# Softmax over the diagonal of each batch's x times y transposed

A Trainium2 kernel in Tile, and a series of changes to it. Each change is traced through the code, then its result is given.

The kernel works in eight steps, each loading 32 rows of 512 elements per partition into `xs[t % 2]` and `ys`; four steps fill the 128 columns of one half's `diag` tile, with each batch spread over 32 partitions. In the first seven steps VectorE multiplies the rows, and VectorE and ScalarE share the row sums (at `t` = 4 VectorE makes them all), while the last step uses fused `dot` calls that start as pieces of the load arrive. The last row of the last step is cut in two: its first partial sum is put in the extra column of `xs[1]` and joins the second through the extra column of `ys`, which holds 1.0. The second half's exponentials use a maximum over its first 96 columns, and the exact version is stored instead under `tc.If` when the sum of those exponentials grows too large. The code issues DMAs and engine work without explicit semaphores, so the order comes from the tracked reads and writes of the tiles.

## The reference

~~~python
import numpy as np
def setup_inputs():
    B, N, D = 8, 4096, 512
    return {
        "x": np.random.randn(B, N, D).astype(np.float32),
        "y": np.random.randn(B, N, D).astype(np.float32),
    }
def reference(x, y):
    gram = np.matmul(x, y.transpose(0, 2, 1))
    diag = np.diagonal(gram, axis1=1, axis2=2)
    diag = diag - diag.max(axis=-1, keepdims=True)
    exp = np.exp(diag)
    return (exp / exp.sum(axis=-1, keepdims=True)).astype(np.float32)
import numpy as _np_drawn
_drawn = setup_inputs
def setup_inputs():
    _np_drawn.random.seed(257031952)
    return _drawn()
~~~

## The kernel

This version passes the check below.

~~~python
from contextlib import ExitStack
import concourse.bass as bass
import concourse.tile as tile
from concourse import bass_utils, mybir
from concourse import bass_isa
from concourse._compat import with_exitstack
@with_exitstack
def kernel_body(
    ctx: ExitStack,
    tc: tile.TileContext,
    x: bass.AP,
    y: bass.AP,
    out: bass.AP,
):
    nc = tc.nc
    ctx.enter_context(tc.manual_schedule())
    f32 = mybir.dt.float32
    Alu = mybir.AluOpType
    Act = mybir.ActivationFunctionType
    X = mybir.AxisListType.X
    B, N, D = x.shape
    P = nc.NUM_PARTITIONS
    G = 32
    Q = P // G
    C = N // G
    R = 32
    K = 6
    W = 2
    F = 17
    V = 9
    L = 320
    EXPONENT, TOP = 0x7F800000, 0x71000000
    S = B // Q * (C // R)
    xv = x.rearrange("(s b) (j c) d -> s (b j) c d", b=Q, j=G)
    yv = y.rearrange("(s b) (j c) d -> s (b j) c d", b=Q, j=G)
    ov = out.rearrange("(s b) (j c) -> s (b j) c", b=Q, j=G)
    big = ctx.enter_context(tc.tile_pool(name="big", bufs=1))
    small = ctx.enter_context(tc.tile_pool(name="small", bufs=1))
    xs = [big.tile([P, R * D + i], f32, name=f"xs{i}") for i in range(2)]
    ys = big.tile([P, R * D + 1], f32, name="ys")
    side = big.tile([P, K * D], f32, name="side")
    diag = [small.tile([P, C + i], f32, name=f"diag{i}") for i in range(B // Q)]
    res = [small.tile([P, C], f32, name=f"res{i}") for i in range(B // Q)]
    got = small.tile([P, W + R - V], f32, name="got")
    def column(name):
        return small.tile([P, 1], f32, name=name)
    whole = small.tile([1, 1], f32, name="whole")
    def columns(t, r0, n):
        c0 = t % (C // R) * R + r0
        return slice(c0, c0 + n)
    def rows(tile_, r0, n):
        return tile_[:, r0 * D : (r0 + n) * D].rearrange("p (r d) -> p r d", d=D)
    def dots_of(t, r0, n):
        return diag[t * R // C][:, columns(t, r0, n)]
    def load(tile_, view, t, r0, n):
        nc.sync.dma_start(out=rows(tile_, r0, n), in_=view[t * R // C, :, columns(t, r0, n), :])
    def load_x(t, r0, n):
        load(xs[t % 2], xv, t, r0, n)
    def load_y(t, r0, n):
        load(ys, yv, t, r0, n)
    def products(t, r0, n, yt):
        xt = rows(xs[t % 2], r0, n)
        nc.vector.tensor_tensor(out=xt, in0=xt, in1=yt, op=Alu.mult)
    def sums(t, r0, n):
        nc.vector.tensor_reduce(out=dots_of(t, r0, n), in_=rows(xs[t % 2], r0, n), axis=X, op=Alu.add)
    def sums_act(t, r0, n, got):
        for r in range(n):
            row = xs[t % 2][:, (r0 + r) * D : (r0 + r + 1) * D]
            nc.scalar.activation(out=row, in_=row, func=Act.Copy, accum_out=got[:, r : r + 1])
    def dot(t, e0, n, got):
        xt = xs[t % 2][:, e0 : e0 + n]
        nc.vector.scalar_tensor_tensor(
            out=xt, in0=xt, scalar=1.0, in1=ys[:, e0 : e0 + n], op0=Alu.mult, op1=Alu.mult, accum_out=got
        )
    def over_quadrant(name, column, op, negate=False):
        got = small.tile([P, 1], f32, name=name)
        nc.vector.tensor_reduce(
            out=got, in_=column.to_broadcast([P, G]), axis=X, op=op, negate=negate, apply_transpose=True
        )
        return got
    def largest(out, d):
        nc.vector.tensor_reduce(out=out, in_=d, axis=X, op=Alu.max)
    def exps(i, d):
        mxp = small.tile([P, 1], f32, name=f"mxp{i}")
        largest(mxp, d)
        nmx = over_quadrant(f"nmx{i}", mxp, Alu.max, negate=True)
        sump = small.tile([P, 1], f32, name=f"sump{i}")
        nc.scalar.activation(out=res[i], in_=diag[i][:, :C], func=Act.Exp, bias=nmx, scale=1.0, accum_out=sump)
        return sump
    def normalize(i, sump):
        total = over_quadrant(f"sum{i}", sump, Alu.add)
        rc = small.tile([P, 1], f32, name=f"rc{i}")
        nc.vector.reciprocal(out=rc, in_=total)
        nc.vector.tensor_single_scalar(out=res[i], in_=res[i], scalar=rc, op=Alu.mult)
    nc.vector.addr_align(128, offset=0, max_nops=0)
    nc.scalar.addr_align(128, offset=0, max_nops=0)
    for _ in range(5):
        nc.sync.drain()
    nc.vector.memset(ys[:, R * D : R * D + 1], 1.0)
    for t in range(S - 2):
        if t == 0:
            load_x(t, 0, 2)
        load_x(t, 2 if t == 0 else 0, R - 2 if t == 0 else R)
        load_y(t, 0, R)
        nc.scalar.activation(out=side, in_=ys[:, (R - K) * D : R * D], func=Act.Copy)
        if t == C // R:
            normalize(0, sump)
        products(t, 0, R - K, rows(ys, 0, R - K))
        products(t, R - K, K, rows(side, 0, K))
        w = 0 if t == C // R else W
        sums(t, 0, R - w)
        sums_act(t, R - w, w, got if t == S - 3 else dots_of(t, R - w, w))
        if t == C // R - 1:
            sump = exps(0, diag[0])
    t = S - 2
    load_x(t, 0, R)
    for r0, n in ((0, F), (F, R - F)):
        load_y(t, r0, n)
        products(t, r0, n, rows(ys, r0, n))
    sums(t, R - V, V)
    sums_act(t, 0, R - V, got[:, W:])
    c0 = columns(t, 0, R).start
    nc.vector.tensor_copy(out=diag[1][:, c0 - W : c0 + R - V], in_=got)
    t += 1
    H = C - R
    largest(diag[1][:, C:], diag[1][:, :H])
    nm0 = over_quadrant("nm0", diag[1][:, C:], Alu.max, negate=True)
    x1, y1, done = 0, 0, 0
    for n, m in ((15, F), (8, 8), (5, 4), (2, 2)):
        for tile_, view, r0, k in ((xs[t % 2], xv, x1, n), (ys, yv, y1, m)):
            load(tile_, view, t, r0, k)
            if tile_ is ys:
                y1 += m
            else:
                x1 += n
            while done < min(x1, y1):
                dot(t, done * D, D, dots_of(t, done, 1))
                done += 1
    E = R * D
    cut = E - L
    tail = xv[t * R // C].rearrange("p c d -> p (c d)")
    o = columns(t, 0, R).start * D
    nc.sync.dma_start(out=xs[t % 2][:, x1 * D : cut], in_=tail[:, o + x1 * D : o + cut])
    load_y(t, y1, R - y1)
    nc.sync.dma_start(out=xs[t % 2][:, cut:E], in_=tail[:, o + cut : o + E])
    for p, n in ((0, G), (G, G), (2 * G, G), (3 * G, G)):
        nc.sync.dma_start(out=ov[0, p : p + n, :], in_=res[0][p : p + n, :])
    dot(t, (R - 2) * D, D, dots_of(t, R - 2, 1))
    dot(t, (R - 1) * D, D - L, xs[t % 2][:, E:])
    dot(t, cut, L + 1, dots_of(t, R - 1, 1))
    sump = column("sump1")
    nc.scalar.activation(out=res[1], in_=diag[1][:, :C], func=Act.Exp, bias=nm0, scale=1.0, accum_out=sump)
    mxp = column("mxp1")
    largest(mxp, diag[1][:, H:])
    nc.gpsimd.tensor_reduce(out=whole, in_=sump, axis=mybir.AxisListType.C, op=Alu.add)
    normalize(1, sump)
    nc.scalar.dma_start(out=ov[1], in_=res[1])
    nmx = over_quadrant("nmx1", mxp, Alu.max, negate=True)
    sumx = column("sumx")
    resx = small.tile([P, C], f32, name="resx")
    nc.scalar.activation(out=resx, in_=diag[1][:, :C], func=Act.Exp, bias=nmx, scale=1.0, accum_out=sumx)
    totalx = over_quadrant("totalx", sumx, Alu.add)
    rcx = column("rcx")
    nc.vector.reciprocal(out=rcx, in_=totalx)
    nc.vector.tensor_single_scalar(out=resx, in_=resx, scalar=rcx, op=Alu.mult)
    bits = nc.values_load(whole.bitcast(mybir.dt.int32), engines=(mybir.EngineType.SP,))
    with tc.If((bits & EXPONENT) >= TOP):
        nc.sync.dma_start(out=ov[1], in_=resx)
_INS = ['x', 'y']
_OUTS = [((8, 4096), 'float32')]
def kernel(**inputs):
    import numpy as _np
    import concourse.bacc as _bacc
    import concourse.tile as _tile
    from concourse import mybir as _mybir
    from concourse.bass_utils import run_bass_kernel_spmd as _run
    nc = _bacc.Bacc("TRN2", target_bir_lowering=False, num_devices=1)
    arrays, args = {}, []
    for name in _INS:
        a = _np.ascontiguousarray(inputs[name])
        if a.dtype.kind in "iu":
            a = a.astype(_np.int64)
        arrays[f"in_{name}_dram"] = a
        args.append(nc.dram_tensor(f"in_{name}_dram", a.shape, _mybir.dt.from_np(a.dtype), kind="ExternalInput").ap())
    for i, (shape, dtype) in enumerate(_OUTS):
        dt = _mybir.dt.from_np(_np.dtype(dtype))
        args.append(nc.dram_tensor(f"out_{i}_dram", shape, dt, kind="ExternalOutput").ap())
    with _tile.TileContext(nc) as tc:
        kernel_body(tc, *args)
    r = _run(nc, [arrays], core_ids=[0])
    got = tuple(r.results[0][f"out_{i}_dram"] for i in range(len(_OUTS)))
    return got[0]
~~~

## The check

Each version is built for the chip and then run in the instruction-level simulator with its race detector on. The run must end, and the outputs must be finite and agree with the reference within bounds. A version can fail by a data race (a PSUM bank conflict among them), a semaphore race, a deadlock, NaN or inf, wrong values, a read of memory that it has not written, or a refusal by the build. The simulator fills memory that was never written with NaN and refuses most reads of bytes that still belong to an earlier tile. Tile gives a tile its slot at its first write; tiles of one tag take their slots in the order in which the code first writes them, while other ready work may be reordered; a deadlock over slots is found when the kernel is built.

## Change 1, to the kernel above

~~~diff
--- before.py
+++ after.py
@@ -27,7 +27,7 @@
     K = 6
     W = 2
     F = 17
-    V = 9
+    V = 8
     L = 320
     EXPONENT, TOP = 0x7F800000, 0x71000000
     S = B // Q * (C // R)
@@ -41,9 +41,10 @@
     side = big.tile([P, K * D], f32, name="side")
     diag = [small.tile([P, C + i], f32, name=f"diag{i}") for i in range(B // Q)]
     res = [small.tile([P, C], f32, name=f"res{i}") for i in range(B // Q)]
-    got = small.tile([P, W + R - V], f32, name="got")
     def column(name):
         return small.tile([P, 1], f32, name=name)
+    parts = small.tile([P, 5], f32, name="parts")
+    others = column("others")
     whole = small.tile([1, 1], f32, name="whole")
     def columns(t, r0, n):
         c0 = t % (C // R) * R + r0
@@ -63,10 +64,10 @@
         nc.vector.tensor_tensor(out=xt, in0=xt, in1=yt, op=Alu.mult)
     def sums(t, r0, n):
         nc.vector.tensor_reduce(out=dots_of(t, r0, n), in_=rows(xs[t % 2], r0, n), axis=X, op=Alu.add)
-    def sums_act(t, r0, n, got):
-        for r in range(n):
-            row = xs[t % 2][:, (r0 + r) * D : (r0 + r + 1) * D]
-            nc.scalar.activation(out=row, in_=row, func=Act.Copy, accum_out=got[:, r : r + 1])
+    def sums_act(t, r0, n):
+        for r in range(r0, r0 + n):
+            row = xs[t % 2][:, r * D : (r + 1) * D]
+            nc.scalar.activation(out=row, in_=row, func=Act.Copy, accum_out=dots_of(t, r, 1))
     def dot(t, e0, n, got):
         xt = xs[t % 2][:, e0 : e0 + n]
         nc.vector.scalar_tensor_tensor(
@@ -107,9 +108,8 @@
             normalize(0, sump)
         products(t, 0, R - K, rows(ys, 0, R - K))
         products(t, R - K, K, rows(side, 0, K))
-        w = 0 if t == C // R else W
-        sums(t, 0, R - w)
-        sums_act(t, R - w, w, got if t == S - 3 else dots_of(t, R - w, w))
+        sums(t, 0, R - W)
+        sums_act(t, R - W, W)
         if t == C // R - 1:
             sump = exps(0, diag[0])
     t = S - 2
@@ -118,15 +118,19 @@
         load_y(t, r0, n)
         products(t, r0, n, rows(ys, r0, n))
     sums(t, R - V, V)
-    sums_act(t, 0, R - V, got[:, W:])
-    c0 = columns(t, 0, R).start
-    nc.vector.tensor_copy(out=diag[1][:, c0 - W : c0 + R - V], in_=got)
+    sums_act(t, 0, R - V)
     t += 1
     H = C - R
     largest(diag[1][:, C:], diag[1][:, :H])
     nm0 = over_quadrant("nm0", diag[1][:, C:], Alu.max, negate=True)
+    nc.vector.memset(ys[:, R * D : R * D + 1], 1.0)
+    def exps_ahead(c0, c1, part):
+        nc.scalar.activation(
+            out=res[1][:, c0:c1], in_=diag[1][:, c0:c1], func=Act.Exp, bias=nm0, scale=1.0, accum_out=part
+        )
+    exps_ahead(0, H, parts[:, 0:1])
     x1, y1, done = 0, 0, 0
-    for n, m in ((15, F), (8, 8), (5, 4), (2, 2)):
+    for i, (n, m) in enumerate(((15, F), (8, 8), (5, 4), (2, 2))):
         for tile_, view, r0, k in ((xs[t % 2], xv, x1, n), (ys, yv, y1, m)):
             load(tile_, view, t, r0, k)
             if tile_ is ys:
@@ -146,12 +150,15 @@
     for p, n in ((0, G), (G, G), (2 * G, G), (3 * G, G)):
         nc.sync.dma_start(out=ov[0, p : p + n, :], in_=res[0][p : p + n, :])
     dot(t, (R - 2) * D, D, dots_of(t, R - 2, 1))
+    exps_ahead(C - 4, C - 1, parts[:, 4:5])
+    nc.scalar.activation(out=parts, in_=parts, func=Act.Copy, accum_out=others)
     dot(t, (R - 1) * D, D - L, xs[t % 2][:, E:])
     dot(t, cut, L + 1, dots_of(t, R - 1, 1))
-    sump = column("sump1")
-    nc.scalar.activation(out=res[1], in_=diag[1][:, :C], func=Act.Exp, bias=nm0, scale=1.0, accum_out=sump)
+    exps_ahead(C - 1, C, None)
     mxp = column("mxp1")
     largest(mxp, diag[1][:, H:])
+    sump = column("sump1")
+    nc.vector.tensor_tensor(out=sump, in0=res[1][:, C - 1 :], in1=others, op=Alu.add)
     nc.gpsimd.tensor_reduce(out=whole, in_=sump, axis=mybir.AxisListType.C, op=Alu.add)
     normalize(1, sump)
     nc.scalar.dma_start(out=ov[1], in_=res[1])
~~~

The change sums all of `sums_act`'s rows straight into `diag`, computes the last half's exponentials in pieces through `exps_ahead`, and adds `parts` into `others` early. Two things are to be checked: whether every column of `parts` is written before the `Act.Copy` that sums it, and whether every column of `res[1]` holds its exponential before `normalize(1, sump)` scales it.

`parts` is `[P, 5]`. Its slices are passed as `accum_out` by two calls: `exps_ahead(0, H, parts[:, 0:1])` ahead of the load loop and `exps_ahead(C - 4, C - 1, parts[:, 4:5])` behind it, which write columns 0 and 4. The loop now counts `i`, but its body consists of `load` and `dot` calls, whose targets are `xs`, `ys` and `diag[1]`. Then `nc.scalar.activation(out=parts, in_=parts, func=Act.Copy, accum_out=others)` reads all five columns. Columns 1, 2 and 3 have never been written.

With `H` = 96 and `C` = 128, the three `exps_ahead` calls fill columns 0 to 95, 124 to 126 and 127 of `res[1]`. Columns 96 to 123 are empty when `normalize(1, sump)` multiplies all 128, which is a second fault. It is met later: the multiply needs `rc`, `rc` needs the total of `sump`, and `sump` adds `others`, the output of the Copy. The read of `parts` comes first, and on a chip it would add leftover bytes to the denominator.

Verdict: it reads memory that it has not written, or goes out of bounds.

Result: the version read memory that it had not written, or went out of bounds.

~~~text
RuntimeError: Attempt to read data for sbuf tensor parts_71 (id: 14) accessed memory that's partially uninitialized
~~~

## Change 2, to the kernel above

~~~diff
--- before.py
+++ after.py
@@ -27,7 +27,7 @@
     K = 6
     W = 2
     F = 17
-    V = 9
+    V = 8
     L = 320
     EXPONENT, TOP = 0x7F800000, 0x71000000
     S = B // Q * (C // R)
@@ -41,9 +41,10 @@
     side = big.tile([P, K * D], f32, name="side")
     diag = [small.tile([P, C + i], f32, name=f"diag{i}") for i in range(B // Q)]
     res = [small.tile([P, C], f32, name=f"res{i}") for i in range(B // Q)]
-    got = small.tile([P, W + R - V], f32, name="got")
     def column(name):
         return small.tile([P, 1], f32, name=name)
+    parts = small.tile([P, 5], f32, name="parts")
+    others = column("others")
     whole = small.tile([1, 1], f32, name="whole")
     def columns(t, r0, n):
         c0 = t % (C // R) * R + r0
@@ -63,10 +64,10 @@
         nc.vector.tensor_tensor(out=xt, in0=xt, in1=yt, op=Alu.mult)
     def sums(t, r0, n):
         nc.vector.tensor_reduce(out=dots_of(t, r0, n), in_=rows(xs[t % 2], r0, n), axis=X, op=Alu.add)
-    def sums_act(t, r0, n, got):
-        for r in range(n):
-            row = xs[t % 2][:, (r0 + r) * D : (r0 + r + 1) * D]
-            nc.scalar.activation(out=row, in_=row, func=Act.Copy, accum_out=got[:, r : r + 1])
+    def sums_act(t, r0, n):
+        for r in range(r0, r0 + n):
+            row = xs[t % 2][:, r * D : (r + 1) * D]
+            nc.scalar.activation(out=row, in_=row, func=Act.Copy, accum_out=dots_of(t, r, 1))
     def dot(t, e0, n, got):
         xt = xs[t % 2][:, e0 : e0 + n]
         nc.vector.scalar_tensor_tensor(
@@ -96,7 +97,6 @@
     nc.scalar.addr_align(128, offset=0, max_nops=0)
     for _ in range(5):
         nc.sync.drain()
-    nc.vector.memset(ys[:, R * D : R * D + 1], 1.0)
     for t in range(S - 2):
         if t == 0:
             load_x(t, 0, 2)
@@ -107,9 +107,8 @@
             normalize(0, sump)
         products(t, 0, R - K, rows(ys, 0, R - K))
         products(t, R - K, K, rows(side, 0, K))
-        w = 0 if t == C // R else W
-        sums(t, 0, R - w)
-        sums_act(t, R - w, w, got if t == S - 3 else dots_of(t, R - w, w))
+        sums(t, 0, R - W)
+        sums_act(t, R - W, W)
         if t == C // R - 1:
             sump = exps(0, diag[0])
     t = S - 2
@@ -118,15 +117,19 @@
         load_y(t, r0, n)
         products(t, r0, n, rows(ys, r0, n))
     sums(t, R - V, V)
-    sums_act(t, 0, R - V, got[:, W:])
-    c0 = columns(t, 0, R).start
-    nc.vector.tensor_copy(out=diag[1][:, c0 - W : c0 + R - V], in_=got)
+    sums_act(t, 0, R - V)
     t += 1
     H = C - R
     largest(diag[1][:, C:], diag[1][:, :H])
     nm0 = over_quadrant("nm0", diag[1][:, C:], Alu.max, negate=True)
+    nc.vector.memset(ys[:, R * D : R * D + 1], 1.0)
+    def exps_ahead(c0, c1, part):
+        nc.scalar.activation(
+            out=res[1][:, c0:c1], in_=diag[1][:, c0:c1], func=Act.Exp, bias=nm0, scale=1.0, accum_out=part
+        )
+    exps_ahead(0, H, parts[:, 0:1])
     x1, y1, done = 0, 0, 0
-    for n, m in ((15, F), (8, 8), (5, 4), (2, 2)):
+    for i, (n, m) in enumerate(((15, F), (8, 8), (5, 4), (2, 2))):
         for tile_, view, r0, k in ((xs[t % 2], xv, x1, n), (ys, yv, y1, m)):
             load(tile_, view, t, r0, k)
             if tile_ is ys:
@@ -136,6 +139,8 @@
             while done < min(x1, y1):
                 dot(t, done * D, D, dots_of(t, done, 1))
                 done += 1
+        if i < 3:
+            exps_ahead(H + x1 - n, H + x1, parts[:, i + 1 : i + 2])
     E = R * D
     cut = E - L
     tail = xv[t * R // C].rearrange("p c d -> p (c d)")
@@ -146,12 +151,15 @@
     for p, n in ((0, G), (G, G), (2 * G, G), (3 * G, G)):
         nc.sync.dma_start(out=ov[0, p : p + n, :], in_=res[0][p : p + n, :])
     dot(t, (R - 2) * D, D, dots_of(t, R - 2, 1))
+    exps_ahead(C - 4, C - 1, parts[:, 4:5])
+    nc.scalar.activation(out=parts, in_=parts, func=Act.Copy, accum_out=others)
     dot(t, (R - 1) * D, D - L, xs[t % 2][:, E:])
     dot(t, cut, L + 1, dots_of(t, R - 1, 1))
-    sump = column("sump1")
-    nc.scalar.activation(out=res[1], in_=diag[1][:, :C], func=Act.Exp, bias=nm0, scale=1.0, accum_out=sump)
+    exps_ahead(C - 1, C, None)
     mxp = column("mxp1")
     largest(mxp, diag[1][:, H:])
+    sump = column("sump1")
+    nc.vector.tensor_tensor(out=sump, in0=res[1][:, C - 1 :], in1=others, op=Alu.add)
     nc.gpsimd.tensor_reduce(out=whole, in_=sump, axis=mybir.AxisListType.C, op=Alu.add)
     normalize(1, sump)
     nc.scalar.dma_start(out=ov[1], in_=res[1])
~~~

The change writes `sums_act` results directly into `diag`, moves the memset of `ys`'s extra column later, and computes the final exponentials piecewise with `exps_ahead`. Two things are to be checked: whether the memset of `ys[:, R * D : R * D + 1]` precedes the last `dot`'s read, and whether the `exps_ahead` ranges cover `res[1]` and `parts` completely, each after its dots are in `diag[1]`.

The memset now stands after `nm0` and before the load loop; `dot(t, cut, L + 1, dots_of(t, R - 1, 1))` stands behind that loop, also on `nc.vector`. Both touch column 16384 of `ys`, so Tile tracks a read-after-write edge between them. Every `load_y` goes through `rows` and ends below 32 · 512 = 16384, so the 1.0 survives; the products, the `side` copy and the other dots read below that column too.

At `t` = 7, row r lands in column 96 + r. Pass 0 has `x1` = 15 and `y1` = 17, so dots 0 to 14 precede the exponentials of 96 to 110. Pass 1 (23, 25) reaches row 22 before 111 to 118; pass 2 (28, 29) reaches row 27 before 119 to 123. Pass 3 (30, 31) adds rows 28 and 29; these and row 30's dot precede 124 to 126, and row 31's precedes 127. With 0 to 95 from the first call, all 128 columns of `res[1]` are filled.

The slices of `parts` are 0, then 1, 2, 3 from `i + 1`, then 4. All five precede the `Act.Copy`, and `sump` adds column 127 to their sum.

Verdict: it passes the check.

Result: the version passed the check.

## Change 3, on top of change 2

~~~diff
--- before.py
+++ after.py
@@ -29,7 +29,7 @@
     F = 17
     V = 8
     L = 320
-    EXPONENT, TOP = 0x7F800000, 0x71000000
+    TOP = 1e30
     S = B // Q * (C // R)
     xv = x.rearrange("(s b) (j c) d -> s (b j) c d", b=Q, j=G)
     yv = y.rearrange("(s b) (j c) d -> s (b j) c d", b=Q, j=G)
@@ -39,13 +39,13 @@
     xs = [big.tile([P, R * D + i], f32, name=f"xs{i}") for i in range(2)]
     ys = big.tile([P, R * D + 1], f32, name="ys")
     side = big.tile([P, K * D], f32, name="side")
+    psum = ctx.enter_context(tc.tile_pool(name="psum", bufs=1, space=bass.MemoryType.PSUM))
     diag = [small.tile([P, C + i], f32, name=f"diag{i}") for i in range(B // Q)]
     res = [small.tile([P, C], f32, name=f"res{i}") for i in range(B // Q)]
-    def column(name):
-        return small.tile([P, 1], f32, name=name)
+    exp0 = small.tile([P, C], f32, name="exp0")
     parts = small.tile([P, 5], f32, name="parts")
-    others = column("others")
-    whole = small.tile([1, 1], f32, name="whole")
+    ones = small.tile([P, 1], f32, name="ones")
+    nc.gpsimd.memset(ones, 1.0)
     def columns(t, r0, n):
         c0 = t % (C // R) * R + r0
         return slice(c0, c0 + n)
@@ -125,7 +125,7 @@
     nc.vector.memset(ys[:, R * D : R * D + 1], 1.0)
     def exps_ahead(c0, c1, part):
         nc.scalar.activation(
-            out=res[1][:, c0:c1], in_=diag[1][:, c0:c1], func=Act.Exp, bias=nm0, scale=1.0, accum_out=part
+            out=exp0[:, c0:c1], in_=diag[1][:, c0:c1], func=Act.Exp, bias=nm0, scale=1.0, accum_out=part
         )
     exps_ahead(0, H, parts[:, 0:1])
     x1, y1, done = 0, 0, 0
@@ -139,8 +139,6 @@
             while done < min(x1, y1):
                 dot(t, done * D, D, dots_of(t, done, 1))
                 done += 1
-        if i < 3:
-            exps_ahead(H + x1 - n, H + x1, parts[:, i + 1 : i + 2])
     E = R * D
     cut = E - L
     tail = xv[t * R // C].rearrange("p c d -> p (c d)")
@@ -152,27 +150,34 @@
         nc.sync.dma_start(out=ov[0, p : p + n, :], in_=res[0][p : p + n, :])
     dot(t, (R - 2) * D, D, dots_of(t, R - 2, 1))
     exps_ahead(C - 4, C - 1, parts[:, 4:5])
+    others = small.tile([P, 1], f32, name="others")
     nc.scalar.activation(out=parts, in_=parts, func=Act.Copy, accum_out=others)
     dot(t, (R - 1) * D, D - L, xs[t % 2][:, E:])
     dot(t, cut, L + 1, dots_of(t, R - 1, 1))
     exps_ahead(C - 1, C, None)
-    mxp = column("mxp1")
+    mxp = small.tile([P, 1], f32, name="mxp")
     largest(mxp, diag[1][:, H:])
-    sump = column("sump1")
-    nc.vector.tensor_tensor(out=sump, in0=res[1][:, C - 1 :], in1=others, op=Alu.add)
-    nc.gpsimd.tensor_reduce(out=whole, in_=sump, axis=mybir.AxisListType.C, op=Alu.add)
-    normalize(1, sump)
+    sump = small.tile([P, 1], f32, name="sump")
+    nc.vector.tensor_tensor(out=sump, in0=exp0[:, C - 1 :], in1=others, op=Alu.add)
+    total = over_quadrant("total", sump, Alu.add)
+    rc = small.tile([P, 1], f32, name="rc")
+    nc.vector.reciprocal(out=rc, in_=total)
+    nc.vector.tensor_single_scalar(out=res[1], in_=exp0, scalar=rc, op=Alu.mult)
     nc.scalar.dma_start(out=ov[1], in_=res[1])
-    nmx = over_quadrant("nmx1", mxp, Alu.max, negate=True)
-    sumx = column("sumx")
+    all_ = psum.tile([1, 1], f32, name="all_")
+    nc.tensor.matmul(all_, lhsT=sump, rhs=ones, start=True, stop=True)
+    fits = small.tile([1, 1], mybir.dt.int32, name="fits")
+    nc.vector.tensor_single_scalar(out=fits, in_=all_, scalar=TOP, op=Alu.is_lt)
+    nmx = over_quadrant("nmx", mxp, Alu.max, negate=True)
+    sumx = small.tile([P, 1], f32, name="sumx")
     resx = small.tile([P, C], f32, name="resx")
     nc.scalar.activation(out=resx, in_=diag[1][:, :C], func=Act.Exp, bias=nmx, scale=1.0, accum_out=sumx)
     totalx = over_quadrant("totalx", sumx, Alu.add)
-    rcx = column("rcx")
+    rcx = small.tile([P, 1], f32, name="rcx")
     nc.vector.reciprocal(out=rcx, in_=totalx)
     nc.vector.tensor_single_scalar(out=resx, in_=resx, scalar=rcx, op=Alu.mult)
-    bits = nc.values_load(whole.bitcast(mybir.dt.int32), engines=(mybir.EngineType.SP,))
-    with tc.If((bits & EXPONENT) >= TOP):
+    fit = nc.values_load(fits, engines=(mybir.EngineType.SP,), min_val=0, max_val=1)
+    with tc.If(fit == 0):
         nc.sync.dma_start(out=ov[1], in_=resx)
 _INS = ['x', 'y']
 _OUTS = [((8, 4096), 'float32')]
~~~

The change puts the early exponentials in `exp0`, drops the `exps_ahead` call inside the load loop, and decides the fallback from a matmul into `all_` compared with `TOP`. Two things are to be checked: whether `fits` is 0 whenever a sum in `sump` has overflowed, and whether every column of `parts` and `exp0` is written before it is read.

`sump` holds one sum of exponentials per partition, all non-negative. The matmul with `lhsT=sump` and `rhs=ones` adds the 128 of them into `all_`, so `all_` is at least as large as each. `fits` is the result of `all_` `Alu.is_lt` `TOP`, with `TOP` = 1e30. An infinite sum is not below 1e30, so `fits` is 0 and `with tc.If(fit == 0):` takes the exact store. This place holds.

Two calls supply slices of `parts`: `exps_ahead(0, H, parts[:, 0:1])` and `exps_ahead(C - 4, C - 1, parts[:, 4:5])`. They write columns 0 and 4 of five. `nc.scalar.activation(out=parts, in_=parts, func=Act.Copy, accum_out=others)` then reads columns 1 to 3 with no value in them.

`exp0` has a matching gap. Its writes cover columns 0 to 95 and 124 to 127, and the multiply into `res[1]` reads all 128. That read waits for `rc`, which comes from `total`, `sump` and so `others`, hence the Copy over `parts` meets unwritten memory first.

Verdict: it reads memory that it has not written, or goes out of bounds.

Result: the version read memory that it had not written, or went out of bounds.

~~~text
RuntimeError: Attempt to read data for sbuf tensor parts_75 (id: 15) accessed memory that's partially uninitialized
~~~

## Change 4, on top of change 2

~~~diff
--- before.py
+++ after.py
@@ -29,7 +29,7 @@
     F = 17
     V = 8
     L = 320
-    EXPONENT, TOP = 0x7F800000, 0x71000000
+    TOP = 1e30
     S = B // Q * (C // R)
     xv = x.rearrange("(s b) (j c) d -> s (b j) c d", b=Q, j=G)
     yv = y.rearrange("(s b) (j c) d -> s (b j) c d", b=Q, j=G)
@@ -39,13 +39,23 @@
     xs = [big.tile([P, R * D + i], f32, name=f"xs{i}") for i in range(2)]
     ys = big.tile([P, R * D + 1], f32, name="ys")
     side = big.tile([P, K * D], f32, name="side")
+    psum = ctx.enter_context(tc.tile_pool(name="psum", bufs=1, space=bass.MemoryType.PSUM))
     diag = [small.tile([P, C + i], f32, name=f"diag{i}") for i in range(B // Q)]
     res = [small.tile([P, C], f32, name=f"res{i}") for i in range(B // Q)]
     def column(name):
         return small.tile([P, 1], f32, name=name)
     parts = small.tile([P, 5], f32, name="parts")
     others = column("others")
+    ones = column("ones")
+    nc.gpsimd.memset(ones, 1.0)
+    every = psum.tile([1, 1], f32, name="every")
     whole = small.tile([1, 1], f32, name="whole")
+    fits = small.tile([1, 1], mybir.dt.int32, name="fits")
+    quads = small.tile([P, P], f32, name="quads")
+    nc.gpsimd.memset(quads, 0.0)
+    for q in range(Q):
+        nc.gpsimd.memset(quads[q * G : (q + 1) * G, q * G : (q + 1) * G], 1.0)
+    total = psum.tile([P, 1], f32, name="total")
     def columns(t, r0, n):
         c0 = t % (C // R) * R + r0
         return slice(c0, c0 + n)
@@ -139,8 +149,6 @@
             while done < min(x1, y1):
                 dot(t, done * D, D, dots_of(t, done, 1))
                 done += 1
-        if i < 3:
-            exps_ahead(H + x1 - n, H + x1, parts[:, i + 1 : i + 2])
     E = R * D
     cut = E - L
     tail = xv[t * R // C].rearrange("p c d -> p (c d)")
@@ -153,15 +161,20 @@
     dot(t, (R - 2) * D, D, dots_of(t, R - 2, 1))
     exps_ahead(C - 4, C - 1, parts[:, 4:5])
     nc.scalar.activation(out=parts, in_=parts, func=Act.Copy, accum_out=others)
+    nc.tensor.matmul(total, lhsT=quads, rhs=others, start=True, stop=False)
+    nc.tensor.matmul(every, lhsT=others, rhs=ones, start=True, stop=False)
     dot(t, (R - 1) * D, D - L, xs[t % 2][:, E:])
     dot(t, cut, L + 1, dots_of(t, R - 1, 1))
     exps_ahead(C - 1, C, None)
     mxp = column("mxp1")
     largest(mxp, diag[1][:, H:])
-    sump = column("sump1")
-    nc.vector.tensor_tensor(out=sump, in0=res[1][:, C - 1 :], in1=others, op=Alu.add)
-    nc.gpsimd.tensor_reduce(out=whole, in_=sump, axis=mybir.AxisListType.C, op=Alu.add)
-    normalize(1, sump)
+    nc.tensor.matmul(total, lhsT=quads, rhs=res[1][:, C - 1 :], start=False, stop=True)
+    nc.tensor.matmul(every, lhsT=res[1][:, C - 1 :], rhs=ones, start=False, stop=True)
+    rc = column("rc1")
+    nc.vector.reciprocal(out=rc, in_=total)
+    nc.vector.tensor_single_scalar(out=res[1], in_=res[1], scalar=rc, op=Alu.mult)
+    nc.scalar.activation(out=whole, in_=every, func=Act.Copy)
+    nc.gpsimd.tensor_single_scalar(out=fits, in_=whole, scalar=TOP, op=Alu.is_lt)
     nc.scalar.dma_start(out=ov[1], in_=res[1])
     nmx = over_quadrant("nmx1", mxp, Alu.max, negate=True)
     sumx = column("sumx")
@@ -171,8 +184,8 @@
     rcx = column("rcx")
     nc.vector.reciprocal(out=rcx, in_=totalx)
     nc.vector.tensor_single_scalar(out=resx, in_=resx, scalar=rcx, op=Alu.mult)
-    bits = nc.values_load(whole.bitcast(mybir.dt.int32), engines=(mybir.EngineType.SP,))
-    with tc.If((bits & EXPONENT) >= TOP):
+    fit = nc.values_load(fits, engines=(mybir.EngineType.SP,), min_val=0, max_val=1)
+    with tc.If(fit == 0):
         nc.sync.dma_start(out=ov[1], in_=resx)
 _INS = ['x', 'y']
 _OUTS = [((8, 4096), 'float32')]
~~~

The change forms the final totals by matmuls accumulating into `total` and `every`, drops the load loop's `exps_ahead` call, and tests overflow through `fits`. Two things are to be checked: whether the interleaved accumulation groups of `total` and `every` leave each other's partial sums intact, and whether all columns of `parts` and `res[1]` are written before they are read.

`total` and `every` are separately named PSUM tiles, and each is padded to one bank. Their groups interleave: two matmuls with `start=True`, then two with `start=False`. The Trainium skill's page "PSUM — Partial Sum Buffer" states that the first matmul of a group clears the written-bits of only the bank that holds its output. The start of `every` therefore leaves the bits of `total` set, and each closing matmul adds to its own partial sum. This place holds.

`parts` has five columns. With the call in the load loop gone, its slices go to `exps_ahead(0, H, parts[:, 0:1])` and `exps_ahead(C - 4, C - 1, parts[:, 4:5])`, so columns 0 and 4 are written. The `Act.Copy` into `others` reads columns 1, 2 and 3 as well, which are unwritten.

`res[1]` lacks columns 96 to 123 in the same way, and the multiply by `rc` reads all 128. But `rc` is the reciprocal of `total`, whose first matmul takes `others` as `rhs`, so the Copy over `parts` is the earlier bad read.

Verdict: it reads memory that it has not written, or goes out of bounds.

Result: the version read memory that it had not written, or went out of bounds.

~~~text
RuntimeError: Attempt to read data for sbuf tensor parts_74 (id: 14) accessed memory that's partially uninitialized
~~~
